# Layer-0 start-up rebuilt: activation and weight loads in slices, with splits, transposes and q/k/v matmuls interleaved per contraction chunk

A Trainium2 kernel in Tile, reviewed for correctness before it was run.

## The reference

~~~python
import math
import jax, jax.numpy as jnp
from jax import lax
import numpy as np
D_MODEL = 1024
BATCH = 1
SEQ = 256
DEPTH = 2
N_MIXERS = 2
DIFF_HEADS = 8
DIFF_HEAD_DIM = D_MODEL // DIFF_HEADS // 2
MOBA_HEADS = 16
MOBA_HEAD_DIM = D_MODEL // MOBA_HEADS
MOBA_BLOCK = 256
MOBA_TOPK = 3
D_FF = 4 * D_MODEL
Q_BLOCK = 128
MOBA_Q_CHUNK = 32
RMS_EPS = 1e-6
NEG_INF = -1e30
N_DIFF_LAYERS = (DEPTH + N_MIXERS - 1) // N_MIXERS
kernel_name = "diffattn_moba_interleaved_hybrid"
def alibi_slopes(n_heads):
    return np.array([2.0 ** (-8.0 * (h + 1) / n_heads) for h in range(n_heads)], dtype=np.float32)
def lambda_init_fn(layer_idx):
    return 0.8 - 0.6 * math.exp(-0.3 * layer_idx)
def rmsnorm(x, g):
    xf = x.astype(jnp.float32)
    y = xf * lax.rsqrt(jnp.mean(xf * xf, axis=-1, keepdims=True) + RMS_EPS) * g.astype(jnp.float32)
    return y.astype(x.dtype)
def squared_relu_mlp(h, w1, w2):
    return jnp.square(jax.nn.relu(h @ w1)) @ w2
def diff_attention(h, w_in, w_out, lam_params, subln_w, lam_init):
    B, T, _ = h.shape
    H, d = DIFF_HEADS, DIFF_HEAD_DIM
    q, k, v = jnp.split(h @ w_in, 3, axis=-1)
    q = q.reshape(B, T, H, 2, d).transpose(3, 0, 2, 1, 4)
    kf = k.reshape(B, T, H, 2, d).transpose(3, 0, 2, 1, 4).astype(jnp.float32)
    v = v.reshape(B, T, H, 2 * d).transpose(0, 2, 1, 3)
    lf = lam_params.astype(jnp.float32)
    lam = jnp.exp(jnp.sum(lf[0] * lf[1])) - jnp.exp(jnp.sum(lf[2] * lf[3])) + lam_init
    slopes = jnp.asarray(alibi_slopes(H))
    kpos = jnp.arange(T)
    scale = d ** -0.5
    def block(i):
        t0 = i * Q_BLOCK
        qb = lax.dynamic_slice_in_dim(q, t0, Q_BLOCK, axis=3).astype(jnp.float32)
        s = jnp.einsum('mbhqd,mbhkd->mbhqk', qb, kf) * scale
        dist = (t0 + jnp.arange(Q_BLOCK))[:, None] - kpos[None, :]
        bias = -slopes[:, None, None] * dist.astype(jnp.float32)
        s = jnp.where(dist >= 0, s + bias, NEG_INF)
        p = jax.nn.softmax(s, axis=-1)
        a = p[0] - lam * p[1]
        return jnp.einsum('bhqk,bhke->bhqe', a.astype(v.dtype), v)
    o = lax.map(block, jnp.arange(T // Q_BLOCK))
    o = o.transpose(1, 0, 3, 2, 4).reshape(B, T, H, 2 * d)
    o = rmsnorm(o, subln_w) * (1.0 - lam_init)
    return o.reshape(B, T, H * 2 * d) @ w_out
def moba_attention(h, w_in, w_out):
    B, T, _ = h.shape
    H, dh, BLK, QC = MOBA_HEADS, MOBA_HEAD_DIM, MOBA_BLOCK, MOBA_Q_CHUNK
    q, k, v = jnp.split(h @ w_in, 3, axis=-1)
    q = q.reshape(B, T, H, dh).transpose(0, 2, 1, 3)
    k = k.reshape(B, T, H, dh).transpose(0, 2, 1, 3)
    v = v.reshape(B, T, H, dh).transpose(0, 2, 1, 3)
    NB = -(-T // BLK)
    pad = NB * BLK - T
    kp = jnp.pad(k, ((0, 0), (0, 0), (0, pad), (0, 0)))
    vp = jnp.pad(v, ((0, 0), (0, 0), (0, pad), (0, 0)))
    kb = kp.reshape(B, H, NB, BLK, dh)
    vb = vp.reshape(B, H, NB, BLK, dh)
    kmean = jnp.mean(kb.astype(jnp.float32), axis=3)
    K_SEL = min(MOBA_TOPK, NB)
    slopes = jnp.asarray(alibi_slopes(H))
    scale = dh ** -0.5
    bi = jnp.arange(B)[:, None, None, None]
    hi = jnp.arange(H)[None, :, None, None]
    def chunk(c):
        t0 = c * QC
        j = t0 // BLK
        qc = lax.dynamic_slice_in_dim(q, t0, QC, axis=2).astype(jnp.float32)
        qpos = t0 + jnp.arange(QC)
        gate = jnp.einsum('bhqd,bhnd->bhqn', qc, kmean)
        gate = jnp.where(jnp.arange(NB) < j, gate, NEG_INF)
        _, idx = lax.top_k(gate, K_SEL)
        valid = jnp.arange(K_SEL) < j
        s0 = j * BLK
        k_own = lax.dynamic_slice_in_dim(kp, s0, BLK, axis=2).astype(jnp.float32)
        v_own = lax.dynamic_slice_in_dim(vp, s0, BLK, axis=2)
        d_own = (qpos[:, None] - (s0 + jnp.arange(BLK))[None, :]).astype(jnp.float32)
        sc_own = jnp.einsum('bhqd,bhkd->bhqk', qc, k_own) * scale - slopes[:, None, None] * d_own
        sc_own = jnp.where(d_own >= 0, sc_own, NEG_INF)
        k_sel = kb[bi, hi, idx]
        v_sel = vb[bi, hi, idx]
        sel_pos = idx[..., None] * BLK + jnp.arange(BLK)
        d_sel = (qpos[None, None, :, None, None] - sel_pos).astype(jnp.float32)
        sc_sel = (jnp.einsum('bhqd,bhqkld->bhqkl', qc, k_sel.astype(jnp.float32)) * scale
                  - slopes[None, :, None, None, None] * d_sel)
        sc_sel = jnp.where(valid[:, None], sc_sel, NEG_INF)
        sc = jnp.concatenate([sc_own, sc_sel.reshape(B, H, QC, K_SEL * BLK)], axis=-1)
        p = jax.nn.softmax(sc, axis=-1)
        p_own = p[..., :BLK].astype(v.dtype)
        p_sel = p[..., BLK:].reshape(B, H, QC, K_SEL, BLK).astype(v.dtype)
        return (jnp.einsum('bhqk,bhkd->bhqd', p_own, v_own)
                + jnp.einsum('bhqkl,bhqkld->bhqd', p_sel, v_sel))
    o = lax.map(chunk, jnp.arange(T // QC))
    o = o.transpose(1, 0, 3, 2, 4).reshape(B, T, H * dh)
    return o @ w_out
def setup_inputs(seed: int = 0) -> dict:
    key = jax.random.key(seed)
    ks = jax.random.split(key, 10)
    f32 = jnp.float32
    x = jax.random.normal(ks[0], (BATCH, SEQ, D_MODEL), f32)
    attn_norm = 1.0 + 0.02 * jax.random.normal(ks[1], (DEPTH, D_MODEL), f32)
    w_in = jax.random.normal(ks[2], (DEPTH, D_MODEL, 3 * D_MODEL), f32) * D_MODEL ** -0.5
    w_out = jax.random.normal(ks[3], (DEPTH, D_MODEL, D_MODEL), f32) * D_MODEL ** -0.5
    diff_lambda = 0.1 * jax.random.normal(ks[4], (N_DIFF_LAYERS, 4, DIFF_HEAD_DIM), f32)
    diff_subln = 1.0 + 0.02 * jax.random.normal(ks[5], (N_DIFF_LAYERS, 2 * DIFF_HEAD_DIM), f32)
    mlp_norm = 1.0 + 0.02 * jax.random.normal(ks[6], (DEPTH, D_MODEL), f32)
    w_ff1 = jax.random.normal(ks[7], (DEPTH, D_MODEL, D_FF), f32) * D_MODEL ** -0.5
    w_ff2 = jax.random.normal(ks[8], (DEPTH, D_FF, D_MODEL), f32) * D_FF ** -0.5
    final_norm = 1.0 + 0.02 * jax.random.normal(ks[9], (D_MODEL,), f32)
    return {"x": x, "attn_norm": attn_norm, "w_in": w_in, "w_out": w_out,
            "diff_lambda": diff_lambda, "diff_subln": diff_subln, "mlp_norm": mlp_norm,
            "w_ff1": w_ff1, "w_ff2": w_ff2, "final_norm": final_norm}
def reference(x, attn_norm, w_in, w_out, diff_lambda, diff_subln, mlp_norm, w_ff1, w_ff2, final_norm):
    h = x
    for i in range(DEPTH):
        hn = rmsnorm(h, attn_norm[i])
        if i % N_MIXERS == 0:
            li = i // N_MIXERS
            m = diff_attention(hn, w_in[i], w_out[i], diff_lambda[li], diff_subln[li], lambda_init_fn(i))
        else:
            m = moba_attention(hn, w_in[i], w_out[i])
        h = h + m
        h = h + squared_relu_mlp(rmsnorm(h, mlp_norm[i]), w_ff1[i], w_ff2[i])
    return rmsnorm(h, final_norm)
_drawn_inputs = setup_inputs
def setup_inputs(seed=0):
    import zlib
    import numpy as np
    out = dict(_drawn_inputs(seed))
    spreads = {}
    factors = {'diff_lambda': 5.625, 'diff_subln': 3.4, 'final_norm': 8.005, 'mlp_norm': 4.487}
    for name, (base, spread) in spreads.items():
        noise = np.random.default_rng([zlib.crc32(name.encode()), seed]).standard_normal(out[name].shape)
        drawn = base * np.exp(spread * noise) if base else spread * noise
        out[name] = __import__('jax').numpy.asarray(drawn.astype(out[name].dtype))
    for name, factor in factors.items():
        out[name] = (out[name] * factor).astype(out[name].dtype)
    return out
~~~

## The kernel before

This version passed the check below.

~~~python
import math
from contextlib import ExitStack
import concourse.bass as bass
import concourse.tile as tile
from concourse import mybir
from concourse.masks import make_identity
from concourse._compat import with_exitstack
F32 = mybir.dt.float32
F32R = mybir.dt.float32r
AF = mybir.ActivationFunctionType
ALU = mybir.AluOpType
P = 128
D = 1024
T = 256
NT = T // P
KC = D // P
FF = 4096
NPAIR = 8
HD = 64
EPS = 1e-6
BIG = 1e33
RING = 2048
LOOK = 3
PIECE = 1024
WARM = 12
LATER = 150
SOONER = 100
@with_exitstack
def kernel_body(
    ctx: ExitStack,
    tc: tile.TileContext,
    x: bass.AP,
    attn_norm: bass.AP,
    w_in: bass.AP,
    w_out: bass.AP,
    diff_lambda: bass.AP,
    diff_subln: bass.AP,
    mlp_norm: bass.AP,
    w_ff1: bass.AP,
    w_ff2: bass.AP,
    final_norm: bass.AP,
    out: bass.AP,
):
    nc = tc.nc
    lam_init = 0.8 - 0.6 * math.exp(0.0)
    const = ctx.enter_context(tc.tile_pool(name="const", bufs=1))
    wraw = ctx.enter_context(tc.tile_pool(name="wraw", bufs=4))
    wsp = ctx.enter_context(tc.tile_pool(name="wsp", bufs=5))
    work = ctx.enter_context(tc.tile_pool(name="work", bufs=2))
    psum = ctx.enter_context(tc.tile_pool(name="psum", bufs=2, space=bass.MemoryType.PSUM))
    xs = const.tile([P, NT, D], F32, name="xs")
    x_v = x[0].rearrange("(t p) d -> p t d", p=P)
    grow0 = const.tile([KC, P], F32, name="grow0")
    NV = 3 * KC + 1
    grow = const.tile([NV, P], F32, name="grow")
    lamt = work.tile([1, 4, HD], F32, tag="on", name="lamt", bufs=3)
    def load_small():
        for k, src in enumerate((mlp_norm[0], attn_norm[1], mlp_norm[1])):
            nc.gpsimd.dma_start(grow[k * KC:(k + 1) * KC], src.rearrange("(a b) -> a b", b=P))
        nc.gpsimd.dma_start(grow[3 * KC:], diff_subln)
        nc.gpsimd.dma_start(lamt, diff_lambda[0][None])
    units = []
    def unit(shape, pieces):
        units.append(dict(shape=shape, pieces=pieces))
        return len(units) - 1
    U = {}
    for i in range(2):
        qkv = w_in[i].rearrange("(kc d) c -> d kc c", d=P)
        wo = w_out[i].rearrange("(h e) d -> e h d", e=P)
        f1 = w_ff1[i].rearrange("(kc d) f -> d kc f", d=P)
        f2 = w_ff2[i].rearrange("(f p) d -> p f d", p=P)
        def qk_unit(h):
            U[i, "qk", h] = unit([P, 2, KC, P], [
                ((slice(None), s, slice(a, a + n)), qkv[:, a:a + n, s * D + h * P: s * D + (h + 1) * P])
                for s in range(2) for n in ((KC, 4)[i == 0 and h == 0],) for a in range(0, KC, n)])
        def v_unit(g):
            for a in range(2):
                U[i, "v", g, a] = unit([P, 4, 512], [
                    ((slice(None),), qkv[:, 4 * a:4 * a + 4, 2 * D + g * 512: 2 * D + (g + 1) * 512])])
        qk_unit(0)
        v_unit(0)
        for h in range(1, 5):
            qk_unit(h)
        v_unit(1)
        for h in range(5, 8):
            qk_unit(h)
        for n in range(2):
            for a in range(2):
                U[i, "wo", n, a] = unit([P, 4, 512], [
                    ((slice(None),), wo[:, 4 * a:4 * a + 4, n * 512:(n + 1) * 512])])
        def f1_unit(j, a):
            c = j * 512 + a * 256
            U[i, "f1", j, a] = unit([P, KC, 256], [((slice(None),), f1[:, :, c:c + 256])])
        def f2_unit(j, a):
            U[i, "f2", j, a] = unit([P, 2, D], [
                ((slice(None),), f2[:, 4 * j + 2 * a: 4 * j + 2 * a + 2, :])])
        for a in range(2):
            f1_unit(0, a)
        for j in range(1, 8):
            for a in range(2):
                f1_unit(j, a)
                f2_unit(j - 1, a)
        for a in range(2):
            f2_unit(7, a)
    def letters(shape):
        return "p a b c -> p (a b c)" if len(shape) == 4 else "p a b -> p (a b)"
    def load(u):
        d = units[u]
        raw = wraw.tile(d["shape"], F32, tag="raw", name=f"raw{u}")
        for where, src in d["pieces"]:
            nc.sync.dma_start(raw[where], src)
        d["raw"] = raw
    def split_piece(u, c, n, eng=nc.vector):
        d = units[u]
        if "hi" not in d:
            d["hi"] = wsp.tile(d["shape"], F32R, tag="hi", name=f"hi{u}")
            d["lo"] = wsp.tile(d["shape"], F32R, tag="lo", name=f"lo{u}")
        r, h, l = (d[k].rearrange(letters(d["shape"]))[:, c:c + n] for k in ("raw", "hi", "lo"))
        nc.scalar.activation(h, r, AF.Copy)
        eng.tensor_tensor(l, r, h.bitcast(F32), op=ALU.subtract)
    state = dict(loaded=0, done=0, ahead=0)
    def load_until(u):
        while state["loaded"] < min(len(units), u):
            load(state["loaded"])
            state["loaded"] += 1
    def split_until(u):
        with tc.high_priority(offset=-LATER):
            while state["done"] < min(len(units), u):
                for c in range(0, RING, PIECE):
                    split_piece(state["done"], c, PIECE)
                state["done"] += 1
    def need(*key):
        u = U[key]
        load_until(u + 7)
        split_until(u + 1 + state["ahead"])
        return units[u]["hi"], units[u]["lo"]
    ident = const.tile([P, P], F32, name="ident")
    make_identity(nc, ident)
    half = const.tile([P, 2], F32, name="half")
    nc.gpsimd.memset(half, -0.5)
    disti = work.tile([P, 384], F32, tag="bias", name="disti", bufs=4)
    dist = const.tile([P, 384], F32, name="dist")
    nc.gpsimd.iota(disti[:, :P], pattern=[[-1, P]], base=0, channel_multiplier=1,
                   allow_small_or_imprecise_dtypes=True)
    nc.gpsimd.iota(disti[:, P:], pattern=[[-1, T]], base=P, channel_multiplier=1,
                   allow_small_or_imprecise_dtypes=True)
    nc.gpsimd.affine_select(out=dist[:, :P], in_=disti[:, :P], pattern=[[-1, P]], base=0,
                            channel_multiplier=1, compare_op=ALU.is_ge, fill=BIG)
    nc.gpsimd.affine_select(out=dist[:, P:], in_=disti[:, P:], pattern=[[-1, T]], base=P,
                            channel_multiplier=1, compare_op=ALU.is_ge, fill=BIG)
    def ps(tag, name, bufs=2):
        return psum.tile([P, 512], F32, tag=tag, name=name, bufs=bufs)
    mm = nc.tensor.matmul
    gT = const.tile([P, KC + NV], F32, name="gT")
    GS = KC + 3 * KC
    def load_gains():
        t = ps("tp", "gps")
        nc.tensor.transpose(t[:, :NV], grow, ident[:NV, :NV])
        nc.vector.tensor_copy(gT[:, KC:], t[:, :NV])
        nc.vector.tensor_scalar(gT[:, GS:], gT[:, GS:], 1.0 - lam_init, None, op0=ALU.mult)
    nlam = const.tile([P, 1], F32, name="nlam")
    def load_lambda():
        both = work.tile([1, 4, HD], F32, tag="on", name="lampr", bufs=3)
        pr, one = both[:, 0:2], both[:, 2:4].rearrange("p a b -> p (a b)")
        sm = const.tile([1, 4], F32, name="lamsm")
        nc.vector.memset(one, 1.0)
        nc.vector.tensor_tensor(pr, lamt[:, 0::2], lamt[:, 1::2], op=ALU.mult)
        nc.vector.reduce_sum(sm[:, 0:2], pr, axis=mybir.AxisListType.X)
        nc.scalar.activation(sm[:, 2:4], sm[:, 0:2], AF.Exp)
        nc.vector.tensor_tensor(sm[:, 0:1], sm[:, 3:4], sm[:, 2:3], op=ALU.subtract)
        nc.vector.tensor_scalar(sm[:, 0:1], sm[:, 0:1], lam_init, None, op0=ALU.subtract)
        t = ps("tp", "lamps")
        mm(t[:, :1], one, sm[:, 0:1], start=True, stop=True)
        nc.vector.tensor_copy(nlam, t[:, :1])
    xT = {}
    def x_out(xt, kc, src, gcol):
        g = gT[:, gcol: gcol + 1]
        nc.scalar.activation(xt[:, kc, :T], src, AF.Copy, scale=g)
        nc.vector.scalar_tensor_tensor(xt[:, kc, T:], src, g, xt[:, kc, :T].bitcast(F32),
                                       op0=ALU.mult, op1=ALU.subtract)
    def boundary(key, n, gcol):
        if n == 0:
            xT[key] = work.tile([P, KC, 2 * T], F32R, tag="xT", name=f"xT_{key}", bufs=1)
        xt = xT[key]
        t_ps = [ps("tp", f"xtp_{key}_{n}_{j}") for j in range(2)]
        for j in range(2):
            for t in range(NT):
                for c in range(2):
                    kc = n * 4 + c * 2 + j
                    nc.tensor.transpose(t_ps[j][:, c * T + t * P: c * T + (t + 1) * P],
                                        xs[:, t, kc * P:(kc + 1) * P], ident)
        for c in range(2):
            for j in range(2):
                kc = n * 4 + c * 2 + j
                x_out(xt, kc, t_ps[j][:, c * T:(c + 1) * T], gcol + kc)
    def sumsq(key, t, n, parts):
        junk = work.tile([P, 512], F32, tag="junk", name=f"junk_{key}_{t}_{n}", bufs=1)
        nc.scalar.activation(junk, xs[:, t, n * 512:(n + 1) * 512], AF.Square,
                             accum_out=parts[:, t, n:n + 1])
    def new_parts(key):
        return work.tile([P, NT, 2], F32, tag="parts", name=f"parts_{key}")
    def mean_eps(key, parts):
        v = work.tile([P, NT], F32, tag="mv", name=f"mv_{key}")
        nc.vector.tensor_tensor(v, parts[:, :, 0], parts[:, :, 1], op=ALU.add)
        nc.vector.tensor_scalar(v, v, 1.0 / D, EPS, op0=ALU.mult, op1=ALU.add)
        return v
    def rsqrt(key, v):
        r = work.tile([P, NT], F32, tag="rs", name=f"rs_{key}")
        nc.gpsimd.tensor_tensor(r, v, half, op=ALU.pow)
        return r
    def start():
        nc.sync.dma_start(xs[:, 0], x_v[:, 0])
        nc.scalar.dma_start(grow0, attn_norm[0].rearrange("(a b) -> a b", b=P))
        nc.sync.dma_start(xs[:, 1], x_v[:, 1])
        load_until(4)
        load_small()
        load_until(6)
        warm = const.tile([P, 2], F32, name="warm")
        nc.vector.memset(warm, 0.0)
        nc.scalar.activation(warm[:, 1:], warm[:, :1], AF.Exp)
        t_ps = ps("mm", "wps")
        for k in range(WARM):
            nc.tensor.transpose(t_ps[:, :P], ident, ident)
        nc.tensor.transpose(t_ps[:, P:P + KC], grow0, ident[:KC, :KC])
        nc.vector.tensor_copy(gT[:, :KC], t_ps[:, P:P + KC])
        parts = new_parts("x")
        xt = xT[0, "a"] = work.tile([P, KC, 2 * T], F32R, tag="xT", name="xT_0a", bufs=1)
        x_ps = [ps(tag, f"xtp0_{j}", bufs) for j, (tag, bufs) in
                enumerate([("acc", 4)] * 4 + [("tp", 2)] * 2 + [("mm", 2)])]
        x_ps = [t_ps[:, :T] for t_ps in x_ps] + [x_ps[4][:, T:]]
        for t in range(NT):
            for kc in range(KC):
                nc.tensor.transpose(x_ps[kc][:, t * P:(t + 1) * P], xs[:, t, kc * P:(kc + 1) * P], ident)
        for n in range(2):
            sumsq("x", 0, n, parts)
        for kc in range(KC):
            x_out(xt, kc, x_ps[kc], kc)
            if kc in (0, 3):
                split_piece(0, kc // 3 * 512, 512)
            if kc == 6:
                split_piece(0, 1024, 512, nc.gpsimd)
        split_piece(0, 1536, 512, nc.gpsimd)
        for c in range(0, RING, 512):
            split_piece(1, c, 512)
        state["done"] = 2
        for n in range(2):
            sumsq("x", 1, n, parts)
        return parts
    slopes8 = [2.0 ** (-8.0 * (h + 1) / 8) for h in range(8)]
    slopes16 = [2.0 ** (-8.0 * (h + 1) / 16) for h in range(16)]
    def mixer(i, parts):
        R = work.tile([P, 2 * T], F32, tag="R", name=f"R{i}", bufs=1)
        S = {}
        def root_r():
            S["r"] = rsqrt(f"a{i}", mean_eps(f"a{i}", parts))
        def scale_r():
            r = S["r"]
            t_ps = ps("tp", f"rps{i}")
            for t in range(NT):
                nc.tensor.transpose(t_ps[:, t * P:(t + 1) * P], r[:, t:t + 1].to_broadcast([P, P]), ident)
            nc.scalar.activation(R[:, :T], t_ps[:, :T], AF.Copy, scale=-HD ** -0.5)
            nc.scalar.activation(R[:, T:], t_ps[:, :T], AF.Copy)
        def qk(h, s, k0, k1, out=True):
            hi, lo = need(i, "qk", h)
            if s == 0 and k0 == 0:
                S["z", h] = ps("mm", f"z{i}_{h}")
            z = S["z", h][:, s * T:(s + 1) * T]
            for kc in range(k0, k1):
                xh, xl = xt[:, kc, :T], xt[:, kc, T:]
                mm(z, hi[:, s, kc], xh, start=s == 0 and kc == 0, stop=False, skip_group_check=True)
                mm(z, hi[:, s, kc], xl, start=False, stop=False, skip_group_check=True)
                mm(z, lo[:, s, kc], xh, start=False, stop=s == 1 and kc == KC - 1, skip_group_check=True)
            if s == 1 and k1 == KC and out:
                qk_out(h)
        def qk_out(h):
            o = work.tile([P, 2 * T], F32, tag="qk", name=f"qk{i}_{h}", bufs=4)
            with tc.high_priority(offset=SOONER):
                nc.vector.tensor_tensor(o, S["z", h], R, op=ALU.mult)
            S["qk", h] = o[:, :T], o[:, T:]
        def v(g, a):
            hi, lo = need(i, "v", g, a)
            if a == 0:
                S["vp", g] = [ps("acc", f"v{i}_{g}_{t}", 4) for t in range(NT)]
            for t in range(NT):
                o = S["vp", g][t]
                for c in range(4):
                    kc = 4 * a + c
                    xh, xl = (xt[:, kc, b + t * P: b + (t + 1) * P] for b in (0, T))
                    mm(o, xh, hi[:, c], start=kc == 0, stop=False)
                    mm(o, xh, lo[:, c], start=False, stop=False)
                    mm(o, xl, hi[:, c], start=False, stop=kc == KC - 1)
                if a == 1:
                    vs = work.tile([P, 512], F32, tag="vs", name=f"vs{i}_{g}_{t}", bufs=4)
                    nc.scalar.activation(vs, o, AF.Copy, scale=S["r"][:, t:t + 1])
                    S["v", g, t] = vs
        blocks = ((0, slice(0, P)), (1, slice(P, 384)))
        def scores(*hs):
            for h in hs:
                S["sp", h] = [ps("acc", f"s{i}_{h}_{m}", 4) for m in range(2)]
            for h in hs:
                q, k = S["qk", h]
                for t, cols in blocks:
                    for m in range(2):
                        hp = slice(m * HD, (m + 1) * HD)
                        mm(S["sp", h][m][:, cols], q[hp, t * P:(t + 1) * P], k[hp, :(t + 1) * P],
                           start=True, stop=True)
            for h in hs:
                soft(h, h >= 6)
        def soft(h, last):
            sl = [slopes8[h]] * 2 if i == 0 else slopes16[2 * h: 2 * h + 2]
            bias = []
            for m in range(2 if i else 1):
                b = work.tile([P, 384], F32, tag="bias", name=f"bias{i}_{h}_{m}", bufs=4)
                nc.gpsimd.tensor_scalar(b, dist, sl[m], 1.0, op0=ALU.mult, op1=ALU.mult)
                bias.append(b)
            mn = work.tile([P, 2, 2], F32, tag="mn", name=f"mn{i}_{h}")
            sums = work.tile([P, 2, 2], F32, tag="sums", name=f"sums{i}_{h}", bufs=3)
            sp = S["sp", h]
            e = [work.tile([P, 384], F32, tag="e", name=f"e{i}_{h}_{m}", bufs=5) for m in range(2)]
            for t, cols in blocks:
                for m in range(2):
                    s = work.tile([P, T], F32, tag="s", name=f"sb{i}_{h}_{m}_{t}", bufs=4)
                    s = s[:, :(t + 1) * P]
                    nc.vector.tensor_tensor_reduce(
                        s, sp[m][:, cols], bias[m if i else 0][:, cols], scale=1.0, scalar=3e38,
                        op0=ALU.add, op1=ALU.min, accum_out=mn[:, m, t:t + 1])
                    nc.scalar.activation(e[m][:, cols], s, AF.Exp, bias=mn[:, m, t:t + 1], scale=-1.0,
                                         accum_out=sums[:, m, t:t + 1])
            c = work.tile([P, 2, 2], F32, tag="c", name=f"c{i}_{h}", bufs=4)
            if i == 0:
                nc.vector.reciprocal(c[:, 0], sums[:, 1])
                nc.vector.scalar_tensor_tensor(c[:, 0], sums[:, 0], nlam, c[:, 0], op0=ALU.mult, op1=ALU.mult)
                nc.vector.scalar_tensor_tensor(c[:, 1], sums[:, 0], EPS, sums[:, 0], op0=ALU.mult, op1=ALU.mult)
                for t, cols in blocks:
                    nc.vector.scalar_tensor_tensor(e[0][:, cols], e[1][:, cols], c[:, 0, t:t + 1],
                                                   e[0][:, cols], op0=ALU.mult, op1=ALU.add)
                S["a", h], S["c", h] = [e[0]], c[:, 1]
            else:
                nc.vector.reciprocal(c, sums)
                for t, cols in blocks:
                    for m in range(2):
                        eng = nc.vector if last else nc.gpsimd
                        eng.tensor_scalar(e[m][:, cols], e[m][:, cols], c[:, m, t:t + 1], None, op0=ALU.mult)
                S["a", h] = e
        def a2(h):
            S["aT", h] = []
            for m, a in enumerate(S["a", h]):
                t_ps = ps("tp", f"at{i}_{h}_{m}")
                for b in range(3):
                    nc.tensor.transpose(t_ps[:, b * P:(b + 1) * P], a[:, b * P:(b + 1) * P], ident)
                aT = work.tile([P, 3, P], F32, tag="aT", name=f"aT{i}_{h}_{m}", bufs=4)
                nc.scalar.activation(aT.rearrange("p a b -> p (a b)"), t_ps[:, :384], AF.Copy)
                S["aT", h].append(aT)
        def o_out(h, src, g):
            oT = work.tile([P, 2 * T], F32R, tag="act", name=f"oT{i}_{h}", bufs=10)
            if g is None:
                nc.scalar.activation(oT[:, :T], src, AF.Copy)
                nc.vector.tensor_tensor(oT[:, T:], src, oT[:, :T].bitcast(F32), op=ALU.subtract)
            else:
                nc.scalar.activation(oT[:, :T], src, AF.Copy, scale=g)
                nc.vector.scalar_tensor_tensor(oT[:, T:], src, g, oT[:, :T].bitcast(F32),
                                               op0=ALU.mult, op1=ALU.subtract)
            S["oT", h] = oT
        def a3(*hs):
            O = {h: ps("tp", f"o{i}_{h}") for h in hs}
            if i == 1:
                for h in hs:
                    for kt in range(NT):
                        for m, aT in enumerate(S["aT", h]):
                            vc = slice((h % 4) * P + m * HD, (h % 4) * P + (m + 1) * HD)
                            mm(O[h][m * HD:(m + 1) * HD, kt * P:T], S["v", h // 4, kt][:, vc],
                               aT[:, 2 * kt: 2 + kt].rearrange("p a b -> p (a b)"),
                               start=kt == 0, stop=kt == 1, skip_group_check=True)
                for h in hs:
                    o_out(h, O[h][:, :T], None)
                return
            for h in hs:
                o = O[h]
                aT, = S["aT", h]
                vc = slice((h % 4) * P, (h % 4 + 1) * P)
                for t in range(NT):
                    for kt in range(t + 1):
                        mm(o[:, t * P:(t + 1) * P], aT[:, t + kt], S["v", h // 4, kt][:, vc],
                           start=kt == 0, stop=kt == t)
                on = work.tile([P, NT, P], F32, tag="on", name=f"on{i}_{h}", bufs=3)
                sq = work.tile([P, NT], F32, tag="sq", name=f"sq{i}_{h}")
                junk = work.tile([P, 512], F32, tag="junk", name=f"sj{i}_{h}", bufs=1)
                for t in range(NT):
                    nc.scalar.activation(junk[:, :P], o[:, t * P:(t + 1) * P], AF.Square,
                                         accum_out=sq[:, t:t + 1])
                v2 = work.tile([P, NT], F32, tag="v2", name=f"v2{i}_{h}")
                nc.vector.scalar_tensor_tensor(v2, sq, 1.0 / P, S["c", h], op0=ALU.mult, op1=ALU.add)
                ro = rsqrt(f"o{i}_{h}", v2)
                for t in range(NT):
                    nc.vector.tensor_scalar(on[:, t], o[:, t * P:(t + 1) * P], ro[:, t:t + 1], None, op0=ALU.mult)
                S["on", h] = on
        def a4(h):
            if i == 1:
                return
            t_ps = ps("tp", f"ot{i}_{h}")
            for t in range(NT):
                nc.tensor.transpose(t_ps[:, t * P:(t + 1) * P], S["on", h][:, t], ident)
            o_out(h, t_ps[:, :T], gT[:, GS:])
        def wo(n, t, *hs):
            if ("wo", n, t) not in S:
                S["wo", n, t] = ps("acc", f"wo{i}_{n}_{t}", 4) if n else ps("mm", f"wo{i}_{n}_{t}")
                S["wocount", n, t] = 0
            o = S["wo", n, t]
            for h in hs:
                hi, lo = need(i, "wo", n, h // 4)
                k = S["wocount", n, t]
                S["wocount", n, t] += 1
                oh, ol = (S["oT", h][:, b + t * P: b + (t + 1) * P] for b in (0, T))
                mm(o, oh, hi[:, h % 4], start=k == 0, stop=False)
                mm(o, oh, lo[:, h % 4], start=False, stop=False)
                mm(o, ol, hi[:, h % 4], start=False, stop=k == NPAIR - 1)
        parts2 = new_parts(f"m{i}")
        def wo_out(n, t):
            xc = xs[:, t, n * 512:(n + 1) * 512]
            nc.vector.tensor_tensor(xc, S["wo", n, t], xc, op=ALU.add)
        if i == 0:
            with tc.manual_schedule():
                parts = start()
                root_r()
                xt = xT[i, "a"]
                qk(0, 0, 0, 8, out=False)
                qk(0, 1, 0, 8, out=False)
                v(0, 0)
                split_until(3)
                scale_r()
                qk_out(0)
                split_until(5)
                v(0, 1)
            state["ahead"] = LOOK
            load_gains()
            load_lambda()
        else:
            xt = xT[i, "a"]
            qk(0, 0, 0, 4); qk(0, 1, 0, 4)
            v(0, 0)
            root_r()
            scale_r()
            qk(0, 0, 4, 8); qk(0, 1, 4, 8)
            v(0, 1)
        with tc.manual_schedule(engines={mybir.EngineType.PE}):
            qk(1, 0, 0, 8); qk(1, 1, 0, 8)
            for p in range(1, 4):
                A, B = 2 * p, 2 * p + 1
                a, b = A - 4, B - 4
                qk(A, 0, 0, 8)
                if i == 1 and p > 1:
                    a2(b)
                scores(A - 2, B - 2)
                if i == 0 and p > 1:
                    a3(b)
                qk(A, 1, 0, 8)
                if p > 1:
                    if i == 0:
                        a4(a)
                    else:
                        a3(a, b)
                qk(B, 0, 0, 8)
                if i == 0:
                    a2(A - 2)
                    if p > 1:
                        a4(b)
                qk(B, 1, 0, 8)
                if p == 2:
                    v(1, 0); v(1, 1)
                if i == 0:
                    a3(A - 2)
                    a2(B - 2)
                else:
                    a2(A - 2)
            def wo0(*hs):
                for h in hs:
                    wo(0, 0, h); wo(0, 1, h)
            if i == 0:
                wo0(0)
                a3(5)
                scores(6, 7)
                wo0(1)
                a4(4)
                wo0(2)
                a4(5)
                wo0(3, 4)
                a2(6)
                wo0(5)
                a3(6)
                a2(7)
                wo(1, 0, 0, 1)
                a3(7)
                wo(1, 0, 2, 3)
                a4(6)
                wo(1, 0, 4, 5)
                a4(7)
            else:
                wo0(0)
                a2(5)
                scores(6, 7)
                wo0(1)
                a3(4, 5)
                wo0(2, 3)
                a2(6)
                wo(1, 0, 0, 1)
                a2(7)
                wo0(4, 5)
                a3(6, 7)
                wo(1, 0, 2, 3, 4, 5)
            wo0(6)
            wo(1, 0, 6)
            wo(1, 1, 0, 1, 2)
            wo(0, 0, 7)
            wo_out(0, 0)
            wo(0, 1, 7)
            wo_out(0, 1)
            for t in range(NT):
                sumsq(f"m{i}", t, 0, parts2)
            wo(1, 0, 7)
            wo_out(1, 0)
            wo(1, 1, 3)
            boundary((i, "m"), 0, (1 + 2 * i) * KC)
            wo(1, 1, 4, 5, 6, 7)
            wo_out(1, 1)
            for t in range(NT):
                sumsq(f"m{i}", t, 1, parts2)
        return parts2
    def mlp(i, parts):
        xt = xT[i, "m"]
        v = mean_eps(f"m{i}", parts)
        r2 = work.tile([P, NT], F32, tag="r2", name=f"r2_{i}")
        nc.vector.reciprocal(r2, v)
        if i == 1:
            fg = [work.tile([P, 512], F32, tag="vs", name=f"fg{n}", bufs=4) for n in range(2)]
            for n in range(2):
                nc.sync.dma_start(fg[n], final_norm[None, n * 512:(n + 1) * 512].to_broadcast([P, 512]))
        hT = {}
        Z = {}
        def f1(f, k0, k1):
            hi, lo = need(i, "f1", f // 4, (f % 4) // 2)
            c = slice((f % 2) * P, (f % 2 + 1) * P)
            if k0 == 0:
                Z[f] = ps("acc", f"f{i}_{f}", 4) if f in (2, 3) else ps("mm", f"f{i}_{f}")
            z = Z[f]
            for kc in range(k0, k1):
                mm(z, hi[:, kc, c], xt[:, kc], start=kc == 0, stop=False, skip_group_check=True)
                mm(z[:, :T], lo[:, kc, c], xt[:, kc, :T], start=False, stop=kc == KC - 1, skip_group_check=True)
            if k1 < KC:
                return
            zs = work.tile([P, T], F32, tag="on", name=f"zs{i}_{f}", bufs=3)
            nc.scalar.activation(zs, z[:, T:], AF.Copy)
            nc.vector.tensor_tensor(zs, z[:, :T], zs, op=ALU.add)
            nc.vector.scalar_tensor_tensor(zs, zs, 0.0, zs, op0=ALU.max, op1=ALU.mult)
            h = work.tile([P, 2 * T], F32R, tag="act", name=f"h{i}_{f}", bufs=10)
            nc.scalar.activation(h[:, :T], zs, AF.Copy)
            nc.vector.tensor_tensor(h[:, T:], zs, h[:, :T].bitcast(F32), op=ALU.subtract)
            hT[f] = h
        acc = {}
        def f2(f, t, ns):
            hi, lo = need(i, "f2", f // 4, (f % 4) // 2)
            for n in ns:
                if (n, t) not in acc:
                    acc[n, t] = ps("acc", f"y{i}_{n}_{t}", 4)
            hh, hl = (hT[f][:, b + t * P: b + (t + 1) * P] for b in (0, T))
            for a, ws in ((hh, (hi, lo)), (hl, (hi,))):
                for n in ns:
                    for w in ws:
                        mm(acc[n, t], a, w[:, f % 2, n * 512:(n + 1) * 512],
                           start=f == 0 and w is hi and a is hh, skip_group_check=i == 1,
                           stop=a is hl and (f == FF // P - 1 or (i == 1 and f == FF // P - 5)))
        def y_out(n, t):
            xc = xs[:, t, n * 512:(n + 1) * 512]
            nc.vector.scalar_tensor_tensor(xc, acc[n, t], r2[:, t:t + 1], xc, op0=ALU.mult, op1=ALU.add)
        f1(0, 0, 4)
        boundary((i, "m"), 1, (1 + 2 * i) * KC)
        for f in range(1, 4):
            f1(f, 0, 4)
        for f in (0, 2, 3, 1):
            f1(f, 4, 8)
        for f in range(4, 32):
            f1(f, 0, 8)
            for t in range(NT):
                f2(f - 4, t, (0, 1))
        if i == 0:
            parts3 = new_parts("e0")
            for t in range(NT):
                for f in range(28, 32):
                    f2(f, t, (0,))
                y_out(0, t)
                sumsq(f"e{i}", t, 0, parts3)
            for f in range(28, 32):
                f2(f, 0, (1,))
            y_out(1, 0)
            boundary((1, "a"), 0, 2 * KC)
            for f in range(28, 32):
                f2(f, 1, (1,))
            y_out(1, 1)
            for t in range(NT):
                sumsq(f"e{i}", t, 1, parts3)
            boundary((1, "a"), 1, 2 * KC)
        else:
            junk = work.tile([P, 512], F32, tag="junk", name="junkf", bufs=1)
            vt = [work.tile([P, 6], F32, tag="vt", name=f"vt{t}") for t in range(NT)]
            xg = wraw.tile([P, NT, D], F32, tag="raw", name="xg")
            tail = ps("mm", "ytail")[:, :T]
            def out_piece(t, a, b, queue):
                queue.dma_start(out[0, t * P:(t + 1) * P, a:b], xg[:, t, a:b])
            def y_add(t, a, b, src):
                xc = xs[:, t, a:b]
                nc.vector.scalar_tensor_tensor(xc, src, r2[:, t:t + 1], xc, op0=ALU.mult, op1=ALU.add)
            def y_sq(t, a, b, k, eng="act"):
                xc = xs[:, t, a:b]
                if eng == "dve":
                    nc.vector.tensor_tensor_reduce(junk[:, :b - a], xc, xc, scale=1.0 / D, scalar=0.0,
                                                   op0=ALU.mult, op1=ALU.add, accum_out=vt[t][:, k:k + 1])
                else:
                    nc.scalar.activation(junk[:, :b - a], xc, AF.Square, scale=D ** -0.5, accum_out=vt[t][:, k:k + 1])
            def gain(t, a, b):
                nc.gpsimd.tensor_tensor(xg[:, t, a:b], xs[:, t, a:b], fg[a // 512][:, a % 512:a % 512 + b - a], op=ALU.mult)
            def fold(t, k):
                v = vt[t]
                if k == 0:
                    nc.vector.tensor_scalar(v[:, 3:4], v[:, 0:1], EPS, None, op0=ALU.add)
                else:
                    nc.vector.tensor_tensor(v[:, 3:4], v[:, 3:4], v[:, k:k + 1], op=ALU.add)
            def root(t):
                nc.gpsimd.tensor_tensor(vt[t][:, 5:6], vt[t][:, 3:4], half[:, 0:1], op=ALU.pow)
                return vt[t][:, 5:6]
            def f2_cols(o, t, a, b, opens):
                for f in range(28, 32):
                    hi, lo = need(i, "f2", f // 4, (f % 4) // 2)
                    hh, hl = (hT[f][:, c + t * P: c + (t + 1) * P] for c in (0, T))
                    for s, w in ((hh, hi), (hh, lo), (hl, hi)):
                        mm(o, s, w[:, f % 2, 512 + a:512 + b], start=opens and f == 28 and w is hi and s is hh,
                           stop=f == FF // P - 1 and s is hl, skip_group_check=True)
            def scale_act(t, a, b, r):
                nc.scalar.activation(xg[:, t, a:b], xg[:, t, a:b], AF.Copy, scale=r)
            with tc.manual_schedule():
                for f in range(28, 32):
                    f2(f, 0, (0, 1))
                for n in range(2):
                    y_add(0, n * 512, (n + 1) * 512, acc[n, 0])
                    y_sq(0, n * 512, (n + 1) * 512, n)
                    gain(0, n * 512, (n + 1) * 512)
                fold(0, 0)
                fold(0, 1)
                r0 = root(0)
                for f in range(28, 32):
                    f2(f, 1, (0,))
                y_add(1, 0, 512, acc[0, 1])
                scale_act(0, 0, 512, r0)
                out_piece(0, 0, 512, nc.sync)
                y_sq(1, 0, 512, 0)
                gain(1, 0, 512)
                f2_cols(acc[1, 1][:, :T], 1, 0, T, False)
                y_add(1, 512, 1024, acc[1, 1])
                y_sq(1, 512, 768, 1)
                fold(1, 0)
                gain(1, 512, 768)
                scale_act(0, 512, 1024, r0)
                out_piece(0, 512, 1024, nc.sync)
                f2_cols(tail, 1, T, 2 * T, True)
                y_add(1, 768, 1024, tail)
                y_sq(1, 768, 1024, 2, "dve")
                fold(1, 1)
                fold(1, 2)
                r1 = root(1)
                nc.vector.tensor_scalar(xg[:, 1, 512:768], xg[:, 1, 512:768], r1, None, op0=ALU.mult)
                out_piece(1, 512, 768, nc.sync)
                scale_act(1, 0, 512, r1)
                out_piece(1, 0, 512, nc.scalar)
                nc.vector.scalar_tensor_tensor(xg[:, 1, 768:], xs[:, 1, 768:], r1, fg[1][:, T:], op0=ALU.mult, op1=ALU.mult)
                out_piece(1, 768, 1024, nc.sync)
        return parts3 if i == 0 else None
    parts = None
    for i in range(2):
        parts = mixer(i, parts)
        parts = mlp(i, parts)
_INS = ["x", "attn_norm", "w_in", "w_out", "diff_lambda", "diff_subln", "mlp_norm", "w_ff1", "w_ff2",
        "final_norm"]
_OUTS = [((1, 256, 1024), "float32")]
def kernel(**inputs):
    import numpy as _np
    import concourse.bacc as _bacc
    import concourse.tile as _tile
    from concourse import mybir as _mybir
    from concourse.bass_utils import run_bass_kernel_spmd as _run
    nc = _bacc.Bacc("TRN2", target_bir_lowering=False, num_devices=1)
    arrays, args = {}, []
    for name in _INS:
        a = _np.ascontiguousarray(inputs[name])
        arrays[f"in_{name}_dram"] = a
        args.append(nc.dram_tensor(f"in_{name}_dram", a.shape, _mybir.dt.from_np(a.dtype), kind="ExternalInput").ap())
    for i, (shape, dtype) in enumerate(_OUTS):
        dt = _mybir.dt.from_np(_np.dtype(dtype))
        args.append(nc.dram_tensor(f"out_{i}_dram", shape, dt, kind="ExternalOutput").ap())
    with _tile.TileContext(nc) as tc:
        kernel_body(tc, *args)
    r = _run(nc, [arrays], core_ids=[0])
    got = tuple(r.results[0][f"out_{i}_dram"] for i in range(len(_OUTS)))
    return got[0]
~~~

## The change

The opening of layer 0 becomes a pipeline over the eight 128-wide chunks of the model dimension, so the first matmuls no longer wait for all of `x`. Loads of `x`, the first q/k unit and the first v units are cut into four groups and issued in the order they are used. Each chunk is then transposed, split into high and low float32r parts and fed at once to the q, k and v accumulations. The gain and lambda preparation moves into the same hand-ordered section, and helpers such as `qk_mm`, `v_mm`, `split_tiles` and `split_part` are factored out so that both layers share them.

~~~diff
--- before.py
+++ after.py
@@ -21,9 +21,9 @@
 BIG = 1e33
 RING = 2048
 LOOK = 3
 PIECE = 1024
-WARM = 12
+WARM = 10
 LATER = 150
 SOONER = 100
 @with_exitstack
 def kernel_body(
@@ -71,9 +71,9 @@
         f2 = w_ff2[i].rearrange("(f p) d -> p f d", p=P)
         def qk_unit(h):
             U[i, "qk", h] = unit([P, 2, KC, P], [
                 ((slice(None), s, slice(a, a + n)), qkv[:, a:a + n, s * D + h * P: s * D + (h + 1) * P])
-                for s in range(2) for n in ((KC, 4)[i == 0 and h == 0],) for a in range(0, KC, n)])
+                for s in range(2) for n in ((KC, 2)[i == 0 and h == 0],) for a in range(0, KC, n)])
         def v_unit(g):
             for a in range(2):
                 U[i, "v", g, a] = unit([P, 4, 512], [
                     ((slice(None),), qkv[:, 4 * a:4 * a + 4, 2 * D + g * 512: 2 * D + (g + 1) * 512])])
@@ -109,16 +109,19 @@
         raw = wraw.tile(d["shape"], F32, tag="raw", name=f"raw{u}")
         for where, src in d["pieces"]:
             nc.sync.dma_start(raw[where], src)
         d["raw"] = raw
-    def split_piece(u, c, n, eng=nc.vector):
+    def split_tiles(u):
         d = units[u]
         if "hi" not in d:
             d["hi"] = wsp.tile(d["shape"], F32R, tag="hi", name=f"hi{u}")
             d["lo"] = wsp.tile(d["shape"], F32R, tag="lo", name=f"lo{u}")
-        r, h, l = (d[k].rearrange(letters(d["shape"]))[:, c:c + n] for k in ("raw", "hi", "lo"))
+        return d["raw"], d["hi"], d["lo"]
+    def split_part(r, h, l):
         nc.scalar.activation(h, r, AF.Copy)
-        eng.tensor_tensor(l, r, h.bitcast(F32), op=ALU.subtract)
+        nc.vector.tensor_tensor(l, r, h.bitcast(F32), op=ALU.subtract)
+    def split_piece(u, c, n):
+        split_part(*(k.rearrange(letters(units[u]["shape"]))[:, c:c + n] for k in split_tiles(u)))
     state = dict(loaded=0, done=0, ahead=0)
     def load_until(u):
         while state["loaded"] < min(len(units), u):
             load(state["loaded"])
@@ -158,20 +161,20 @@
         nc.tensor.transpose(t[:, :NV], grow, ident[:NV, :NV])
         nc.vector.tensor_copy(gT[:, KC:], t[:, :NV])
         nc.vector.tensor_scalar(gT[:, GS:], gT[:, GS:], 1.0 - lam_init, None, op0=ALU.mult)
     nlam = const.tile([P, 1], F32, name="nlam")
-    def load_lambda():
-        both = work.tile([1, 4, HD], F32, tag="on", name="lampr", bufs=3)
-        pr, one = both[:, 0:2], both[:, 2:4].rearrange("p a b -> p (a b)")
-        sm = const.tile([1, 4], F32, name="lamsm")
-        nc.vector.memset(one, 1.0)
-        nc.vector.tensor_tensor(pr, lamt[:, 0::2], lamt[:, 1::2], op=ALU.mult)
-        nc.vector.reduce_sum(sm[:, 0:2], pr, axis=mybir.AxisListType.X)
-        nc.scalar.activation(sm[:, 2:4], sm[:, 0:2], AF.Exp)
-        nc.vector.tensor_tensor(sm[:, 0:1], sm[:, 3:4], sm[:, 2:3], op=ALU.subtract)
-        nc.vector.tensor_scalar(sm[:, 0:1], sm[:, 0:1], lam_init, None, op0=ALU.subtract)
+    lam_ab = work.tile([1, 4, HD], F32, tag="on", name="lampr", bufs=3)
+    lam_s = const.tile([1, 4], F32, name="lamsm")
+    def lambda_sums():
+        nc.vector.memset(lam_ab[:, 2:4], 1.0)
+        nc.vector.tensor_tensor(lam_ab[:, 0:2], lamt[:, 0::2], lamt[:, 1::2], op=ALU.mult)
+        nc.vector.reduce_sum(lam_s[:, 0:2], lam_ab[:, 0:2], axis=mybir.AxisListType.X)
+    def lambda_out():
+        nc.scalar.activation(lam_s[:, 2:4], lam_s[:, 0:2], AF.Exp)
+        nc.vector.tensor_tensor(lam_s[:, 0:1], lam_s[:, 3:4], lam_s[:, 2:3], op=ALU.subtract)
+        nc.vector.tensor_scalar(lam_s[:, 0:1], lam_s[:, 0:1], lam_init, None, op0=ALU.subtract)
         t = ps("tp", "lamps")
-        mm(t[:, :1], one, sm[:, 0:1], start=True, stop=True)
+        mm(t[:, :1], lam_ab[:, 2:4].rearrange("p a b -> p (a b)"), lam_s[:, 0:1], start=True, stop=True)
         nc.vector.tensor_copy(nlam, t[:, :1])
     xT = {}
     def x_out(xt, kc, src, gcol):
         g = gT[:, gcol: gcol + 1]
@@ -207,46 +210,39 @@
     def rsqrt(key, v):
         r = work.tile([P, NT], F32, tag="rs", name=f"rs_{key}")
         nc.gpsimd.tensor_tensor(r, v, half, op=ALU.pow)
         return r
-    def start():
-        nc.sync.dma_start(xs[:, 0], x_v[:, 0])
+    def start_loads():
         nc.scalar.dma_start(grow0, attn_norm[0].rearrange("(a b) -> a b", b=P))
-        nc.sync.dma_start(xs[:, 1], x_v[:, 1])
-        load_until(4)
+        for u in (1, 0, 2):
+            units[u]["raw"] = wraw.tile(units[u]["shape"], F32, tag="raw", name=f"raw{u}")
+        for g in range(4):
+            c = slice(g * 2 * P, (g + 1) * 2 * P)
+            nc.sync.dma_start(xs[:, :, c], x_v[:, :, c])
+            for where, src in units[0]["pieces"][g::4]:
+                nc.sync.dma_start(units[0]["raw"][where], src)
+            k = slice(2 * (g % 2), 2 * (g % 2) + 2)
+            u = units[1 + g // 2]
+            nc.sync.dma_start(u["raw"][:, k], u["pieces"][0][1][:, k])
+        state["loaded"] = 3
+        load_until(6)
         load_small()
-        load_until(6)
+    def start_warm():
         warm = const.tile([P, 2], F32, name="warm")
         nc.vector.memset(warm, 0.0)
         nc.scalar.activation(warm[:, 1:], warm[:, :1], AF.Exp)
         t_ps = ps("mm", "wps")
         for k in range(WARM):
             nc.tensor.transpose(t_ps[:, :P], ident, ident)
         nc.tensor.transpose(t_ps[:, P:P + KC], grow0, ident[:KC, :KC])
         nc.vector.tensor_copy(gT[:, :KC], t_ps[:, P:P + KC])
-        parts = new_parts("x")
-        xt = xT[0, "a"] = work.tile([P, KC, 2 * T], F32R, tag="xT", name="xT_0a", bufs=1)
-        x_ps = [ps(tag, f"xtp0_{j}", bufs) for j, (tag, bufs) in
-                enumerate([("acc", 4)] * 4 + [("tp", 2)] * 2 + [("mm", 2)])]
-        x_ps = [t_ps[:, :T] for t_ps in x_ps] + [x_ps[4][:, T:]]
-        for t in range(NT):
-            for kc in range(KC):
-                nc.tensor.transpose(x_ps[kc][:, t * P:(t + 1) * P], xs[:, t, kc * P:(kc + 1) * P], ident)
-        for n in range(2):
-            sumsq("x", 0, n, parts)
-        for kc in range(KC):
-            x_out(xt, kc, x_ps[kc], kc)
-            if kc in (0, 3):
-                split_piece(0, kc // 3 * 512, 512)
-            if kc == 6:
-                split_piece(0, 1024, 512, nc.gpsimd)
-        split_piece(0, 1536, 512, nc.gpsimd)
-        for c in range(0, RING, 512):
-            split_piece(1, c, 512)
-        state["done"] = 2
-        for n in range(2):
-            sumsq("x", 1, n, parts)
-        return parts
+    def x_slice(g):
+        t_ps = ps("tp", f"xtp0_{g}")
+        for c in range(2):
+            for t in range(NT):
+                nc.tensor.transpose(t_ps[:, c * T + t * P: c * T + (t + 1) * P],
+                                    xs[:, t, (2 * g + c) * P:(2 * g + c + 1) * P], ident)
+        return t_ps
     slopes8 = [2.0 ** (-8.0 * (h + 1) / 8) for h in range(8)]
     slopes16 = [2.0 ** (-8.0 * (h + 1) / 16) for h in range(16)]
     def mixer(i, parts):
         R = work.tile([P, 2 * T], F32, tag="R", name=f"R{i}", bufs=1)
@@ -261,39 +257,45 @@
             nc.scalar.activation(R[:, :T], t_ps[:, :T], AF.Copy, scale=-HD ** -0.5)
             nc.scalar.activation(R[:, T:], t_ps[:, :T], AF.Copy)
         def qk(h, s, k0, k1, out=True):
             hi, lo = need(i, "qk", h)
+            qk_mm(h, s, k0, k1, hi, lo)
+            if s == 1 and k1 == KC and out:
+                qk_out(h)
+        def qk_mm(h, s, k0, k1, hi, lo):
             if s == 0 and k0 == 0:
                 S["z", h] = ps("mm", f"z{i}_{h}")
             z = S["z", h][:, s * T:(s + 1) * T]
             for kc in range(k0, k1):
                 xh, xl = xt[:, kc, :T], xt[:, kc, T:]
                 mm(z, hi[:, s, kc], xh, start=s == 0 and kc == 0, stop=False, skip_group_check=True)
                 mm(z, hi[:, s, kc], xl, start=False, stop=False, skip_group_check=True)
                 mm(z, lo[:, s, kc], xh, start=False, stop=s == 1 and kc == KC - 1, skip_group_check=True)
-            if s == 1 and k1 == KC and out:
-                qk_out(h)
         def qk_out(h):
             o = work.tile([P, 2 * T], F32, tag="qk", name=f"qk{i}_{h}", bufs=4)
             with tc.high_priority(offset=SOONER):
                 nc.vector.tensor_tensor(o, S["z", h], R, op=ALU.mult)
             S["qk", h] = o[:, :T], o[:, T:]
         def v(g, a):
             hi, lo = need(i, "v", g, a)
-            if a == 0:
+            v_mm(g, [(t, 4 * a + c) for t in range(NT) for c in range(4)], hi, lo)
+            if a == 1:
+                v_out(g)
+        def v_mm(g, tk, hi, lo):
+            if (0, 0) in tk:
                 S["vp", g] = [ps("acc", f"v{i}_{g}_{t}", 4) for t in range(NT)]
-            for t in range(NT):
+            for t, kc in tk:
                 o = S["vp", g][t]
-                for c in range(4):
-                    kc = 4 * a + c
-                    xh, xl = (xt[:, kc, b + t * P: b + (t + 1) * P] for b in (0, T))
-                    mm(o, xh, hi[:, c], start=kc == 0, stop=False)
-                    mm(o, xh, lo[:, c], start=False, stop=False)
-                    mm(o, xl, hi[:, c], start=False, stop=kc == KC - 1)
-                if a == 1:
-                    vs = work.tile([P, 512], F32, tag="vs", name=f"vs{i}_{g}_{t}", bufs=4)
-                    nc.scalar.activation(vs, o, AF.Copy, scale=S["r"][:, t:t + 1])
-                    S["v", g, t] = vs
+                c = kc % 4
+                xh, xl = (xt[:, kc, b + t * P: b + (t + 1) * P] for b in (0, T))
+                mm(o, xh, hi[:, c], start=kc == 0, stop=False)
+                mm(o, xh, lo[:, c], start=False, stop=False)
+                mm(o, xl, hi[:, c], start=False, stop=kc == KC - 1)
+        def v_out(g):
+            for t in range(NT):
+                vs = work.tile([P, 512], F32, tag="vs", name=f"vs{i}_{g}_{t}", bufs=4)
+                nc.scalar.activation(vs, S["vp", g][t], AF.Copy, scale=S["r"][:, t:t + 1])
+                S["v", g, t] = vs
         blocks = ((0, slice(0, P)), (1, slice(P, 384)))
         def scores(*hs):
             for h in hs:
                 S["sp", h] = [ps("acc", f"s{i}_{h}_{m}", 4) for m in range(2)]
@@ -419,22 +421,39 @@
             xc = xs[:, t, n * 512:(n + 1) * 512]
             nc.vector.tensor_tensor(xc, S["wo", n, t], xc, op=ALU.add)
         if i == 0:
             with tc.manual_schedule():
-                parts = start()
+                start_loads()
+                start_warm()
+                parts = new_parts("x")
+                xt = xT[0, "a"] = work.tile([P, KC, 2 * T], F32R, tag="xT", name="xT_0a", bufs=1)
+                xp = x_slice(0)
+                r0, h0, l0 = split_tiles(0)
+                for kc in range(KC):
+                    x_out(xt, kc, xp[:, (kc % 2) * T:(kc % 2 + 1) * T], kc)
+                    split_part(r0[:, :, kc], h0[:, :, kc], l0[:, :, kc])
+                    for s in range(2):
+                        qk_mm(0, s, kc, kc + 1, h0, l0)
+                    if kc % 2 and kc < KC - 1:
+                        xp = x_next
+                    elif kc < KC - 2:
+                        x_next = x_slice(kc // 2 + 1)
+                    r1, h1, l1 = split_tiles(1 + kc // 4)
+                    split_part(r1[:, kc % 4], h1[:, kc % 4], l1[:, kc % 4])
+                    v_mm(0, [(t, kc) for t in range(NT)], h1, l1)
+                    if kc >= 4:
+                        sumsq("x", kc % 2, (kc - 4) // 2, parts)
+                    if kc == 5:
+                        load_gains()
+                        lambda_sums()
+                state["done"] = 3
                 root_r()
-                xt = xT[i, "a"]
-                qk(0, 0, 0, 8, out=False)
-                qk(0, 1, 0, 8, out=False)
-                v(0, 0)
-                split_until(3)
+                split_until(4)
+                lambda_out()
                 scale_r()
                 qk_out(0)
-                split_until(5)
-                v(0, 1)
+                v_out(0)
             state["ahead"] = LOOK
-            load_gains()
-            load_lambda()
         else:
             xt = xT[i, "a"]
             qk(0, 0, 0, 4); qk(0, 1, 0, 4)
             v(0, 0)
~~~

## The check

The check is the build for the chip, then a run in the instruction-level simulator with its race detector on. The run must end, and the outputs must be finite and agree with the reference within bounds. The ways it can end:

A. it passes
B. a data race: two accesses to the same memory (SBUF, PSUM or DRAM) that nothing orders, a PSUM bank conflict among them
C. a semaphore race: a wait that different increments can meet, or an increment or clear that is not ordered with a wait and can change what the wait sees
D. deadlock or hang: instructions wait on each other for ever, whether the build finds the cycle, the simulator stops, or the run times out
E. NaN or inf turns up in an output or on the way
F. wrong values: finite, but they differ from the reference by more than the check allows
G. a read of memory that was never written or still holds another tile's data, or an access out of bounds
H. the build refuses the kernel: no space, an operand or instruction that the hardware rules do not allow, or a check of the builder such as low-precision accumulation
I. the chip stops the program with an error

## The review, before the run

**Weight slots and the blocked sync queue.**
- Tag `raw` has 4 slots. `start_loads` first-writes raw0, raw1 and raw2, then `load_until(6)` adds raw3, raw4 and raw5.
- raw4 must wait for a release on the sync queue. raw1 is last read at kc=3, and raw0 and raw2 at kc=7. These reads are on ACT and DVE, and none needs raw4 or raw5.
- raw3, which `split_until(4)` needs, is queued before raw4. The old version also queued units 4 and 5 ahead of the splits that free them.
- The creation order `(1, 0, 2)` is harmless, because the three tiles fit in four slots.
- `hi` and `lo` have 5 slots and hold units 0 to 3 here.

**Load coverage.**
- With n=2, unit 0 has 8 pieces: s=0 with a=0,2,4,6, then s=1. `pieces[g::4]` picks (s=0, a=2g) and (s=1, a=2g).
- The v units get `k` 0:2 and 2:4 through `units[1 + g // 2]`. All bytes of raw0, raw1, raw2 and `xs` are written once.
- `state["loaded"] = 3` and later `state["done"] = 3` match.

**PSUM tag `tp`, 2 banks.**
- The order is xtp0_0 to xtp0_3, gps, lamps, rps.
- `x_slice(2)` is issued at kc=2 and needs xtp0_0, last read by `x_out` at kc=1.
- `x_slice(3)` at kc=4 needs xtp0_1, last read at kc=3. gps at kc=5 needs xtp0_2, whose last reads come earlier in the same trip.
- `xp` and `x_next` give kc=0,1 slice 0; 2,3 slice 1; 4,5 slice 2; 6,7 slice 3.

**Tags `mm` and `acc`.** `mm` holds wps and z0. `acc` holds two v banks out of four. No ring is overfilled.

**Accumulation flags.**
- In z0 only s=0, kc=0 starts. As the Trainium skill's page "PSUM — Partial Sum Buffer" states, that clears the written-bits of the whole bank. The first s=1 product then overwrites its own half.
- Alternating s per kc adds no second start. Layer 1 already interleaved the halves.
- The v groups sit in separate banks, start at kc=0 and stop at kc=7. `(0, 0) in tk` allocates them once per g.

**Bank sharing between readers.**
- ACT in `x_out(kc+1)` and DVE in `x_out(kc)` can read the same `tp` bank. The same PSUM page counts concurrent reads by two engines as a collision.
- Tile orders same-bank pairs within a tile. The unchanged `boundary` also has two chunks per bank read by both engines, and it passed.

**Engine-order cycles.**
- Per trip, ACT and DVE wait for a slice that PE issued in an earlier trip, or before the loop.
- PE waits for splits and `x_out` of the same trip, which do not wait for its matmuls.
- At kc=5 the DVE gain copy waits for the PE transpose. That follows `v_mm(5)`, whose splits already precede the copy on DVE.
- In the tail, lamps waits for Exp behind the unit-3 split, and rps waits for the gpsimd `pow`. Neither closes a loop.

**Statistics.** For kc=4..7, `sumsq` gets (t,n) = (0,0), (1,0), (0,1), (1,1). All four columns of `parts` are written before `root_r`. `parts` and `xt` are rebound in `mixer`, so the closures see the new tiles.

**Lambda and gains.** `lam_ab` and `lamt` take two of the three `on` slots. The arithmetic and matmul operands are unchanged. `gT[:, KC:]` does not overlap the columns `x_out` reads.

**Access patterns and dtypes.** `r0[:, :, kc]` is [128, 2, 128], with matching strides in raw, hi and lo. `h.bitcast(F32)` keeps the element size, and float32r outputs are still written as float32r. The low part is now always computed on DVE, with the same subtraction.

**Layer 1.** `v` is now `v_mm` followed by `v_out` for a=1. The PE order is unchanged, and `S["r"]` is set before `v_out`.

**Numerics.** Only the interleaving changes. Each bank half still sums kc in ascending order with the same three products.

The least trusted place is the `tp` rotation with two engines reading each slice, followed by the 3-D strided split with `bitcast`.

Chances: A 87%, B 3%, C 1%, D 3%, E 1%, F 2%, G 1%, H 2%, I 0%.

Forecast: A.

## The result

The version passed the check. It also gave the right result on a Trainium2 chip.

## Why

The version passed the check and gave the right result on a Trainium2 chip. No variant with a part left out is shown, so what follows is argued from the code. Every slip named below was not run.

**Interleaved q and k sums.** z0 holds q in columns 0 to 255 and k in columns 256 to 511 of one bank.
- The loop now alternates `for s in range(2): qk_mm(0, s, kc, kc + 1, h0, l0)`. Both sums are therefore open through all eight trips.
- Only `start=s == 0 and kc == 0` starts a group. It clears the written-bits of the whole bank, and k's first product then overwrites its own half.
- A `start` on k's first product would clear q's bits too. q's product of trip 1 would then overwrite its sum from trip 0.
- In layer 0's old order q was complete before k began, so there the same slip would have left q's data alone. The interleaving is what makes the flag matter in layer 0; layer 1 already interleaved the halves of its first head.

**The `tp` ring.** It has two banks, and seven tiles pass through in code order: slices 0 to 3, gps, lamps, rps.
- Slice 2 is written in trip 2, after slice 0's last reader, `x_out` of trip 1.
- Slice 3 is written in trip 4, after slice 1's last reader in trip 3.
- gps comes in trip 5, after that trip's `x_out`, the last reader of slice 2.
- `xp = x_next` on odd trips gives each pair of chunks the matching slice. Switching on even trips would transpose the right data and then read the wrong half-pair.

**The blocked load queue.** Tag `raw` has four slots, and units 0 to 3 fill them.
- The sync queue stops at raw4 until a slot is released, and raw5 needs a second release.
- raw1 is last read in trip 3. raw0 and raw2 are last read in trip 7, and raw3 after the loop. raw5 therefore cannot be loaded before trip 7's splits.
- In trip 5, `load_gains()` needs `grow` and `lambda_sums()` needs `lamt`. Both arrive by `nc.gpsimd.dma_start` in `load_small()`, outside the blocked queue.
- Had `load_small()` used `nc.sync` at its present place after `load_until(6)`, the order would be as follows. The DMA for raw5 comes first in code, the gain copy of trip 5 next, and trip 7's splits last.
- raw5 would wait for trip 7's splits. On VectorE those sit behind the gain copy, which would wait for `grow`, queued behind raw5. That is a cycle.

**Coverage of the sliced loads.** `pieces[g::4]` takes the q piece and the k piece with a = 2g. `units[1 + g // 2]` with `k` fills both v units. `state["loaded"] = 3` and `state["done"] = 3` keep the later helpers from repeating units 0 to 2. Without `done`, `split_until(4)` would split them again.

**Statistics.** Trips 4 to 7 fill `parts` at (t, n) = (0,0), (1,0), (0,1), (1,1), before `root_r()`. A missed column would have been a read of unwritten memory.

**Two readers on one bank.** ScalarE and VectorE both read each slice. As the Trainium skill's page "PSUM — Partial Sum Buffer" says, two engines reading one bank and quadrant at once is an error. Within a chunk, VectorE also reads ScalarE's output in `xt`, so it comes second. No line in the kernel separates one chunk's VectorE read from the next chunk's ScalarE read of the same slice; Tile serializes same-bank accesses of two engines within a tile. `boundary` already relied on this in the version that passed.

The evidence does not settle how much slack each wait has.

## On a chip

The simulator pass leaves open how the engines and DMA queues run against each other under real timing. Where ScalarE and VectorE read one `tp` bank, the order has to come from the waits Tile emits, since the chip does not arbitrate. The chip gave the right result here; how often it was run is not shown.

## The review in hindsight

The forecast was right. The deciding steps were the trip-by-trip walk through the `tp` ring, the check that only s=0, kc=0 starts z0, and the observation that the splits wait for units 0 to 3 only while the sync queue stands at raw4.

There is one real gap. The review closed the blocked queue with "none needs raw4 or raw5", which covers the splits. For trip 5 it wrote "the DVE gain copy waits for the PE transpose", but never asked which queue delivers `grow` and `lamt`. They are requested after `load_until(6)`, and raw5 is not loaded until trip 7's splits, so the answer matters. `nc.gpsimd.dma_start` in `load_small` closes it.

The lines on accumulation flags were right: the alternation adds no second start, and layer 1 already interleaved the halves. What a second start would do to q's sum is spelled out under Why.

## What to carry to other kernels

When two accumulations that share a PSUM bank are interleaved, check again which matmul starts: a second start clears the written-bits of the whole bank, in the 32-partition quadrants it writes, while the first sum is still open. When loads are queued beyond the slots of their tag, list every value that is needed before the release and see which queue brings it. When a load is cut into pieces, list the pieces that each trip takes, and check that the bookkeeping counters agree with what was done by hand.
